# A change to a kernel

A Trainium2 kernel in Tile. Each change is traced through the code before it is run; then its result is given, and at the end why.

## The inputs

From the reference program:

~~~python
D_MODEL = 1024
BATCH = 1
SEQ = 512
DEPTH = 1
DEC_BATCH = 8
DEC_SEQ = 1
PAST_LEN = 1024
PAGE_SIZE = 128
A_HEADS = 4
A_HEAD_DIM = 64
A_QK_DIM = 2 * A_HEAD_DIM
A_V_DIM = 2 * A_HEAD_DIM
A_WIDTH = A_HEADS * A_V_DIM
R_HEAD = 64
R_HEADS = 8
R_WIDTH = R_HEADS * R_HEAD
R_LORA_W = 64
R_LORA_A = 64
R_LORA_G = 128
R_SHIFT_W = 3 * R_WIDTH + R_LORA_W + R_LORA_A + R_LORA_G
D_FF = -(-8 * D_MODEL // (3 * 256)) * 256
OFF_Q = 0
OFF_K = OFF_Q + A_HEADS * A_QK_DIM
OFF_V = OFF_K + A_HEADS * A_QK_DIM
OFF_R = OFF_V + A_WIDTH
OFF_G = OFF_R + R_SHIFT_W
IN_WIDTH = OFF_G + 2 * D_MODEL
Q_BLOCK = 128
NORM_EPS = 1e-6
GN_EPS = 64e-5
kernel_name = "griffin_diffattn_rwkv7_swiglu_step"
_first_inputs = setup_inputs
_narrow_inputs = setup_inputs
~~~

## The kernel

This version passes the check below. Parts that the changes do not touch are left out, as marked.

~~~python
import math
from contextlib import ExitStack
import numpy as np
import concourse.bass as bass
import concourse.tile as tile
from concourse import mybir
F32 = mybir.dt.float32
F32R = mybir.dt.float32r
I32 = mybir.dt.int32
AF = mybir.ActivationFunctionType
ALU = mybir.AluOpType
AX = mybir.AxisListType
PSUM = bass.MemoryType.PSUM
DRAM = bass.MemoryType.DRAM
D = 1024
T = 520
TP = 512
# ... lines 18 to 25 left out
NPOOL = 80
# ... lines 27 to 30 left out
NEG = -1.0e30
# ... lines 32 to 41 left out
CC = {"eps": 0, "gneps": 1, "ln256": 2, "slope": 3, "nslope": 4, "c0": 5, "c1": 6}
# ... lines 43 to 46 left out
def host_consts():
    f = np.float32
    p = np.arange(128)
    c = {}
    c["ident"] = np.eye(128, dtype=f)
    c["ones"] = np.ones((128, 128), f)
    c["blk"] = (p[:, None] // 64 == p[None, :] // 64).astype(f)
    s, t = p[:, None], p[None, :]
    same = s // C == t // C
    excl = (same & (s < t)).astype(f)
    incl = (same & (s <= t)).astype(f)
    tri = np.stack([excl.reshape(128, 4, C), incl.reshape(128, 4, C)], axis=2)
    c["tri"] = np.ascontiguousarray(tri.reshape(128, 256))
    r, q, r2 = p % 32, np.arange(64) // 32, np.arange(64) % 32
# ... lines 61 to 75 stand in the diff
    sv = (pb[:, None, None] == np.arange(8)[None, None, :]) & (ph[:, None, None] == np.arange(4)[None, :, None])
    c["selv"] = sv.astype(f).reshape(128, 32)
    cc = np.zeros((128, NCC), f)
    cc[:, 0] = EPS
    cc[:, 1] = GN_EPS
    cc[:, 2] = 8 * math.log(2.0)
    hh = (p // 2) % 4
    cc[:, 3] = np.array(SLOPE)[hh]
    cc[:, 4] = -np.array(SLOPE)[hh]
    cc[:, 5] = (p % 2 == 0)
# ... lines 86 to 97 stand in the diff
        'snq': 2076,
        'solve': 1848,
        'srwkv': 1570,
        'ak': 3233,
        'snew': 1650,
        'V0': 616,
        'V1': 626,
        'V2': 636,
# ... lines 106 to 119 left out
 'W': {'gate0': 'p',
# ... lines 121 to 133 left out
       'gate8': 'p',
       'gate9': 'p',
       'k': 'd',
       'lora': 'd',
       'prep0': 'p',
       'prep1': 'p',
       'prep2': 'p',
       'prep3': 'p',
# ... lines 142 to 148 stand in the diff
 'raw': 2,
# ... lines 150 to 156 stand in the diff
 'SC': 1}
def body(ctx, tc, A):
    nc = tc.nc
    act, dve, pool, pe, sp = nc.scalar, nc.vector, nc.gpsimd, nc.tensor, nc.sync
    cst = ctx.enter_context(tc.tile_pool(name="cst", bufs=1))
    wp = ctx.enter_context(tc.tile_pool(name="wp", bufs=2))
    xp = ctx.enter_context(tc.tile_pool(name="xp", bufs=1))
    dp = ctx.enter_context(tc.tile_pool(name="dp", bufs=1, space=DRAM))
    p1 = ExitStack()
    psp = p1.enter_context(tc.tile_pool(name="psp", bufs=1, space=PSUM))
    c1 = p1.enter_context(tc.tile_pool(name="c1", bufs=1))
    wk = p1.enter_context(tc.tile_pool(name="wk", bufs=1))
    wload_eng = [dve]
    def Q4(st, name):
        return wk.tile([128, 1040], F32, tag="Q4", bufs=BUFS["Q4"], name=name)
    def T2(st, name, dt=F32):
        return wk.tile([128, T], dt, tag="T2" + st, bufs=BUFS["T2" + st], name=name)
    def SM(st, name, shape, bufs=2):
        return wk.tile(list(shape), F32, tag="sm" + st + name, bufs=bufs, name=name)
    def PS(st):
        return psp.tile([128, 512], F32, tag="S" + st, bufs=BUFS["S" + st], name="ps" + st)
    def PS32(st):
        return PS(st)[:, :32].rearrange("p (h b) -> p h b", h=4)
    def dram(name, shape):
        return dp.tile(shape, F32, name=name)
    gd = dram("gd", [128, 32, 32])
    bkd = dram("bkd", [8, 128, 512])
    vtd = dram("vtd", [512, 512])
    wrd = dram("wrd", [8, 128, 4, 128])
    bvd = dram("bvd", [128, 4, 520])
    td = dram("td", [128, 32, 32])
# ... lines 188 to 194 stand in the diff
        a = A[name]
        t = pool_.tile([rows] + list(a.shape[1:]), F32, name="c_" + name)
        sp.dma_start(out=t, in_=a)
        return t
    def tload(st, name, rows=128):
        t = T2(st, "c_" + name)[0:rows, :TP]
        sp.dma_start(out=t, in_=A[name])
        return t
    with tc.high_priority():
        PVT = load(cst, "pv")
        CCT = load(cst, "cc")
        ONES = load(cst, "ones")
    RSTD = cst.tile([128, T], F32, name="RSTD")
# ... lines 208 to 212 left out
    def bc(ap, n):
        return ap.unsqueeze(2).to_broadcast([ap.shape[0], ap.shape[1], n])
    def wload(src, ncol):
        eng = wload_eng[0]
        with tc.high_priority():
            raw = wp.tile([128, 1024], F32, tag="raw", bufs=BUFS["raw"], name="raw")
            sp.dma_start(out=raw[:, :ncol], in_=src)
            r = []
            for o in range(0, ncol, 512):
                n = min(512, ncol - o)
                hi = wp.tile([128, 512], F32R, tag="whi", bufs=BUFS["w"], name="whi")
                act.copy(out=hi[:, :n], in_=raw[:, o:o + n])
                lo = wp.tile([128, 512], F32R, tag="wlo", bufs=BUFS["w"], name="wlo")
                eng.tensor_tensor(out=lo[:, :n], in0=raw[:, o:o + n], in1=hi.bitcast(F32)[:, :n], op=ALU.subtract)
                r += [(hi[:, i:i + 128], lo[:, i:i + 128]) for i in range(0, n, 128)]
        return r
    HALF = [slice(0, HF), slice(HF, T)]
    def dense_half(ps, wts, xhl, c, first=True, last=True):
        n = len(wts)
        for k in range(n):
            whi, wlo = wts[k]
            xhi, xlo = xhl[k]
# ... lines 235 to 237 left out
    first = list(PLAN["FIRST"])
    def PD():
        if first:
            return PS(first.pop(0))[:, :HF]
        return psp.tile([128, 512], F32, tag="D", bufs=BUFS["D"], name="psD")[:, :HF]
    def dense(wts, xhl, evac):
        for c in HALF:
            ps = PD()
            dense_half(ps, wts, xhl, c)
            with tc.high_priority():
                evac(ps, c)
    def split(src, hi, lo, scale=None):
        if scale is None:
            act.copy(out=hi, in_=src)
            dve.tensor_tensor(out=lo, in0=src, in1=hi.bitcast(F32), op=ALU.subtract)
        else:
            act.activation(out=hi, in_=src, func=AF.Copy, scale=scale)
            dve.scalar_tensor_tensor(out=lo, in0=src, scalar=scale, in1=hi.bitcast(F32), op0=ALU.mult, op1=ALU.subtract)
# ... lines 256 to 268 left out
    def rsq(out, t, in_, n, eps):
        if eps is None:
            lut(out=out, in_=in_, func=AF.Ln, scale=65536.0)
            lut(out=out, in_=out, func=AF.Exp, scale=-0.5, bias=cc("ln256")[0:out.shape[0]])
        else:
            lut(out=out, in_=in_, func=AF.Ln, scale=1.0 / n, bias=cc(eps)[0:out.shape[0]])
            lut(out=out, in_=out, func=AF.Exp, scale=-0.5)
# ... lines 276 to 278 left out
        else:
            dve.scalar_tensor_tensor(out=t, in0=in_, scalar=float(n * EPSV[eps]), in1=t, op0=ALU.add, op1=ALU.mult)
        dve.scalar_tensor_tensor(out=out, in0=t, scalar=-3.0 * n, in1=out, op0=ALU.add, op1=ALU.mult)
# ... lines 282 to 285 left out
    X = xp.tile([128, 8, 2 * T], F32R, tag="X", name="X")
    XHI, XLO = X[:, :, :T], X[:, :, T:]
    xhl = [(XHI[:, k, :], XLO[:, k, :]) for k in range(8)]
    early = {}
    def x_stage():
# ... lines 291 to 294 left out
        for k in range(8):
# ... lines 296 to 298 left out
            if k == PLAN["PRE"]:
                early[24] = wload(A["w_in"][24], 1024)
# ... lines 301 to 303 left out
            if k:
                dve.tensor_tensor(out=xa, in0=xa, in1=sq, op=ALU.add)
        for c in HALF:
            ps = PS("A")[:, :HF]
            pe.matmul(out=ps, lhsT=ONES, rhs=xa[:, c], start=True, stop=True)
            rsq(RSTD[:, c], T2("A", "rt")[:, :HF], ps, D, "eps")
    x_stage()
    BLK = load(c1, "blk")
    IDENT = load(c1, "ident")
# ... lines 313 to 337 left out
    def lora():
# ... lines 339 to 352 left out
        ps = PS("R")
        pe.matmul(out=ps[0:8, :], lhsT=th[0:65, TP:T], rhs=W2A, start=True, stop=True)
        lut(out=sgs[0:8, :TP], in_=ps[0:8, :], func=AF.Sigmoid)
        for hp in range(4):
# ... lines 357 to 360 left out
        ps = PS32("R")
        for hp in range(4):
# ... lines 363 to 369 left out
    DT = c1.tile([128, 16, 4], F32, name="DT")
# ... lines 371 to 375 left out
    def prep(hp):
        tiles = []
# ... lines 378 to 385 left out
        for q in range(2):
# ... lines 387 to 390 left out
            lut(out=e, in_=ps.rearrange("p g x -> p (g x)"), func=AF.Exp, scale=-CDEC)
            lut(out=e3[:, q * 256:(q + 1) * 256].rearrange("p (c t) -> p c t", t=C),
                in_=ps.rearrange("p g (c i t) -> p (g c) i t", c=4, i=2)[:, :, 1, :], func=AF.Exp, scale=CDEC)
            e = e.rearrange("p (c i t) -> p c i t", i=2, t=C)
            act.copy(out=DT[:, 8 * q:8 * q + 8, hp], in_=e[:, :, 1, C - 1])
            e12.append(e)
        inv, nt = T2("R", "kinv")[:, :TP], T2("R", "knt")[:, :TP]
        act.activation(out=nt, in_=kv, func=AF.Square, scale=pv("k_k", hp))
        ps = PS("R")
# ... lines 400 to 407 left out
        dve.tensor_scalar(out=kp, in0=a, scalar1=pv("k_a", hp), scalar2=OKA[:, hp:hp + 1], op0=ALU.mult, op1=ALU.add)
# ... lines 409 to 423 left out
        for h2 in range(2):
            r0, h = 64 * h2, 2 * hp + h2
            ps = PS("R").rearrange("p (a c) -> p a c", a=8)
            for p in range(8):
                for e in range(2):
                    c = slice(64 * e, 64 * e + 64)
                    pe.matmul(out=ps[c, PI(p), :], lhsT=bkp[p // 4][r0:r0 + 64, p % 4, c], rhs=arp[p // 4][r0:r0 + 64, p % 4, c],
                              start=True, stop=True)
            dve.tensor_tensor(out=G[:, h], in0=ps, in1=MASKG.unsqueeze(1).to_broadcast([128, 8, 64]), op=ALU.mult)
            for e in range(2):
                act.dma_start(out=gd.rearrange("(e p h) s t -> e h s p t", e=2, h=8)[e, h], in_=G[64 * e:64 * e + 32, h, :, 0:32])
        yield
        ac = T2("R", "ac")[:, :TP]
        for q in range(2):
            pool.tensor_tensor(out=bks[q], in0=bks[q], in1=bc(DT[:, 8 * q:8 * q + 8, hp], 64), op=ALU.mult)
            act.dma_start(out=wrd[4 * q:4 * q + 4, :, hp, :].rearrange("a p c -> p a c"), in_=arp[q])
            act.copy(out=ac[:, q * 256:(q + 1) * 256].rearrange("p (c t) -> p c t", t=C), in_=ars[q][:, :, 0, :])
        ps = PS("R")
        for g in range(4):
            pe.transpose(out=ps[:, g * 128:(g + 1) * 128], in_=ac[:, g * 128:(g + 1) * 128], identity=IDENT)
        act.copy(out=AT[:, :, hp * 128:(hp + 1) * 128], in_=ps.rearrange("p (g c) -> p g c", g=4))
        for q in range(2):
            ps = PS("R")
            for i in range(4):
                pe.transpose(out=ps[:, i * 128:(i + 1) * 128], in_=bkp[q][:, i, :], identity=IDENT)
            t = T2("R", "bst")[:, :TP]
            act.copy(out=t, in_=ps)
            act.dma_start(out=bkd[4 * q:4 * q + 4, :, hp * 128:(hp + 1) * 128].rearrange("a p c -> p a c"),
                          in_=t.rearrange("p (a c) -> p a c", a=4))
        ps = PS("R")
        for g in range(4):
            pe.transpose(out=ps[:, g * 128:(g + 1) * 128], in_=vv[:, g * 128:(g + 1) * 128], identity=IDENT)
        t = T2("R", "vst")[:, :TP]
        act.copy(out=t, in_=ps)
        act.dma_start(out=vtd[:, hp * 128:(hp + 1) * 128].rearrange("(a p) c -> p a c", p=128), in_=t.rearrange("p (a c) -> p a c", a=4))
        dve.scalar_tensor_tensor(out=kp, in0=rv, scalar=pv("r_k", hp), in1=kp, op0=ALU.mult, op1=ALU.mult)
        ps = PS("R")
# ... lines 461 to 463 left out
    SV = c1.tile([128, 5, 64], F32, name="SV")
    SVV = c1.tile([128, 32], F32, name="SVV")
    def sample_vec():
        kS, rS, vS = KRV[:, 0], KRV[:, 1], KRV[:, 2]
        vec = SM("R", "vec", [128, 4, 5, NB], 1)
        def s32(name):
            return SM("R", name, [128, 4, NB], 1)
        kks, ksq = s32("kks"), s32("ksq")
        dve.tensor_tensor(out=kks, in0=kS, in1=bc(pv("k_k", 0, 4), NB), op=ALU.mult)
        act.activation(out=ksq, in_=kks, func=AF.Square)
        ps = PS32("R")
# ... lines 475 to 481 left out
        dve.tensor_tensor(out=kks, in0=aS, in1=bc(pv("k_a", 0, 4), NB), op=ALU.mult)
        dve.tensor_tensor(out=kks, in0=kks, in1=bc(OKA, NB), op=ALU.add)
# ... lines 484 to 486 left out
        dve.tensor_tensor(out=ksq, in0=rS, in1=bc(pv("r_k", 0, 4), NB), op=ALU.mult)
        dve.tensor_tensor(out=ksq, in0=ksq, in1=vec[:, :, 2, :], op=ALU.mult)
        ps = PS32("R")
# ... lines 490 to 493 left out
        ps = PS("R")
        for hp in range(4):
            pe.transpose(out=ps[0:40, hp * 128:(hp + 1) * 128], in_=vec[:, hp, :, :], identity=IDENT)
        svt = T2("R", "svt")
        act.copy(out=svt[0:40, :TP], in_=ps[0:40, :])
        act.dma_start(out=sd, in_=svt[0:40, :TP])
        sdv = sd.rearrange("(v b) (h j) -> (b h) v j", b=8, j=64)
        sdi = sd.rearrange("(v b) (h i j) -> v i (b h) j", b=8, i=2, j=32)
        for i in range(2):
# ... lines 503 to 511 stand in the diff
        rr = Q4("R", "rr")[:, :1024]
        pool.memset(rr, 0.0)
        pool.memset(rr[:, 0:1024:33], 1.0)
        rr = rr.rearrange("p (s t) -> p s t", t=C)
        tmpr = Q4("R", "tmpr")
        for s in range(C - 1):
            n, m = s + 1, C - 1 - s
            tv = tmpr[:, :n * m].rearrange("p (a b) -> p a b", b=m)
            dve.tensor_tensor(out=tv, in0=rr[:, 0:n, s:s + 1].to_broadcast([128, n, m]),
                              in1=au[:, s:s + 1, s + 1:C].to_broadcast([128, n, m]), op=ALU.mult)
            dve.tensor_tensor(out=rr[:, 0:n, s + 1:C], in0=rr[:, 0:n, s + 1:C], in1=tv, op=ALU.add)
        act.dma_start(out=td, in_=rr)
        for e in range(2):
            for pp in range(2):
                r0 = 32 * (2 * pp + e)
                u0 = 64 * e + 32 * pp
                act.dma_start(out=TT[r0:r0 + 32].rearrange("s g h t -> s (g h) t"), in_=td[u0:u0 + 32].rearrange("u s t -> s u t"))
    YBN = []
    GNW = scaled("gn_w", 4, -1.0 / 128)
    def gnorm(y, rows, c0):
        yv = y[0:rows, :TP].rearrange("p (h i) -> p h i", i=64)
        mean = SM("R", "gmean", [128, 8])
        dve.tensor_reduce(out=mean[0:rows], in_=yv, axis=AX.X, op=ALU.add)
        act.mul(out=mean[0:rows], in_=mean[0:rows], mul=1.0 / 64)
        dve.tensor_tensor(out=yv, in0=yv, in1=bc(mean[0:rows], 64), op=ALU.subtract)
        sq = wk.tile([128, TP], F32, tag="gsq", bufs=1, name="gsq")[0:rows]
        act.activation(out=sq, in_=y[0:rows, :TP], func=AF.Square)
        var = SM("R", "gvar", [128, 8])
        dve.tensor_reduce(out=var[0:rows], in_=sq.rearrange("p (h i) -> p h i", i=64), axis=AX.X, op=ALU.add)
        rs, nt = SM("R", "grs", [128, 8]), SM("R", "gnt", [128, 8])
        rsq(rs[0:rows], nt[0:rows], var[0:rows], 64.0, "gneps")
        dve.tensor_tensor(out=yv, in0=yv, in1=bc(rs[0:rows], 64), op=ALU.mult)
        ps = PS("R")
        for hp in range(4):
            pe.transpose(out=ps[:, hp * 128:hp * 128 + rows], in_=y[0:rows, hp * 128:(hp + 1) * 128], identity=IDENT[0:rows, 0:rows])
        for hp in range(4):
            dve.tensor_scalar(out=YBN[hp][:, c0:c0 + rows], in0=ps[:, hp * 128:hp * 128 + rows], scalar1=GNW[:, hp:hp + 1],
                              scalar2=pv("gn_b", hp), op0=ALU.mult, op1=ALU.add)
    def sample_rwkv():
        sa, ysr = SM("R", "sa", [128, 32], 1), SM("R", "ysr", [128, 32], 1)
        def vb(i):
            return SV[:, i:i + 1, :].to_broadcast([128, 8, 64])
        for q in range(4):
            c = slice(8 * q, 8 * q + 8)
            S = T2("R", "S")[:, :TP].rearrange("p (i j) -> p i j", j=64)
            tmp = T2("R", "Stmp")[:, :TP].rearrange("p (i j) -> p i j", j=64)
            act.dma_start(out=S, in_=A["wkv"][:, c, :])
            pool.tensor_tensor(out=tmp, in0=S, in1=vb(0), op=ALU.mult)
            dve.tensor_reduce(out=sa[:, c], in_=tmp, axis=AX.X, op=ALU.add)
            pool.tensor_tensor(out=S, in0=S, in1=vb(4), op=ALU.mult)
            pool.tensor_tensor(out=tmp, in0=bc(sa[:, c], 64), in1=vb(1), op=ALU.mult)
            pool.tensor_tensor(out=S, in0=S, in1=tmp, op=ALU.add)
            pool.tensor_tensor(out=tmp, in0=bc(SVV[:, c], 64), in1=vb(2), op=ALU.mult)
            pool.tensor_tensor(out=S, in0=S, in1=tmp, op=ALU.add)
            act.dma_start(out=A["o_wkvs"][:, c, :], in_=S)
            pool.tensor_tensor(out=tmp, in0=S, in1=vb(3), op=ALU.mult)
            dve.tensor_reduce(out=ysr[:, c], in_=tmp, axis=AX.X, op=ALU.add)
        act.dma_start(out=yd, in_=ysr)
        ys = wk.tile([128, TP], F32, tag="yg", bufs=2, name="ys")
# ... lines 571 to 574 left out
    st = {}
    def scan_ak(g):
        uvs = []
        ps = PS("R")
        for pp in range(2):
# ... lines 580 to 582 left out
            for e in range(2):
                k = slice(64 * e + 32, 64 * e + 64)
                act.dma_start(out=uv[k, :TP], in_=vtd[p * 64 + e * 32:p * 64 + e * 32 + 32, :])
            for h in range(8):
                for e in range(2):
                    k, o = slice(64 * e + 32, 64 * e + 64), 32 * (2 * pp + e)
                    pe.matmul(out=ps[o:o + 32, h * 64:h * 64 + 64], lhsT=G[k, h, PI(p), 0:32], rhs=uv[k, h * 64:h * 64 + 64],
                              start=True, stop=True)
        ak = T2("R", "ak")[:, :TP]
        act.copy(out=ak, in_=ps)
        return ak, uvs
    def scan_u0(g, ak):
        ps = PS("R")
        for h in range(8):
            for cc4 in range(4):
                k = slice(32 * cc4, 32 * cc4 + 32)
                pe.matmul(out=ps[k, h * 64:h * 64 + 64], lhsT=TT[k, g, h, :], rhs=ak[k, h * 64:h * 64 + 64], start=True, stop=True)
        u0 = T2("R", "u0")[:, :TP]
        act.copy(out=u0, in_=ps)
        return u0
    def scan_w(p):
# ... lines 604 to 618 stand in the diff
        b0 = 64 * pp
        if pp == 0:
            st["y"] = wk.tile([128, TP], F32, tag="yg", bufs=2, name="yg")
        yg = st["y"]
        for e in range(2):
            c = 2 * p + e
            r0, w0 = 64 * e, 32 * (2 * pp + e)
# ... lines 626 to 633 stand in the diff
            else:
                dve.tensor_copy(out=uv[r0:r0 + 32, :TP], in_=u0[w0:w0 + 32, :])
                pool.memset(yg[0:32, :], 0.0)
            ps = PS("C")[:, :256].rearrange("p (h x) -> p h x", h=4)
            for h in range(8):
                j0 = 64 * (h % 2)
# ... lines 640 to 657 stand in the diff
        yg = st["y"]
        ps = PS("R")
        for h in range(8):
            for e in range(2):
                k, o = slice(64 * e, 64 * e + 64), b0 + 32 * e
                pe.matmul(out=ps[o:o + 32, h * 64:h * 64 + 64], lhsT=G[k, h, PI(p), 32:64], rhs=uv[k, h * 64:h * 64 + 64],
                          start=True, stop=True)
        yr = yg[b0:b0 + 64, :TP]
        dve.tensor_tensor(out=yr, in0=ps[b0:b0 + 64, :], in1=yr, op=ALU.add)
# ... lines 667 to 675 stand in the diff
    def qk_proj(lst, n0, h, gain, xs, nm):
        x = T2("A", nm)
        lst.append(x)
        proj(n0 + h, x)
        pool.tensor_copy(out=xs[:, h, :], in_=x[:, TP:])
        y, t = T2("A", "qsq")[:, :TP], T2("A", "qnt")[:, :TP]
        act.activation(out=t, in_=x[:, :TP], func=AF.Square)
        ps = PS("A")
# ... lines 684 to 686 left out
    def qk_norm_s(x, gain):
        y, t = SM("A", "s32", [128, 4, NB]), SM("A", "t32", [128, 4, NB])
        act.activation(out=t, in_=x, func=AF.Square)
        ps = PS32("A")
# ... lines 691 to 694 left out
    GQ = c1.tile([128, 4], F32, name="GQ")
# ... lines 696 to 702 left out
    CF = c1.tile([128, 2], F32, name="CF")
    CFS = c1.tile([128, 1], F32, name="CFS")
    GO = c1.tile([128, 1], F32, name="GO")
    def lam():
        LV = T2("A", "lamv")[:, :256].rearrange("p (a b c) -> p a b c", a=2, b=2)
        act.dma_start(out=LV, in_=A["lamv"])
        lp = SM("A", "lp", [128, 2, 64], 1)
        dve.tensor_tensor(out=lp, in0=LV[:, :, 0, :], in1=LV[:, :, 1, :], op=ALU.mult)
        ls = SM("A", "ls", [128, 2], 1)
        dve.tensor_reduce(out=ls, in_=lp, axis=AX.X, op=ALU.add)
        lut(out=ls, in_=ls, func=AF.Exp)
        dve.tensor_tensor(out=CF[:, 1:2], in0=ls[:, 1:2], in1=ls[:, 0:1], op=ALU.subtract)
        dve.tensor_scalar(out=CF[:, 1:2], in0=CF[:, 1:2], scalar1=-LAM0, scalar2=None, op0=ALU.add)
        dve.memset(CF[:, 0:1], 1.0)
        dve.scalar_tensor_tensor(out=CFS, in0=cc("c1"), scalar=CF[:, 1:2], in1=cc("c0"), op0=ALU.mult, op1=ALU.add)
# ... lines 718 to 725 left out
    def v_proj(h):
# ... lines 727 to 729 left out
        ps = PS("A")
        for kb in range(4):
            pe.transpose(out=ps[:, kb * 128:(kb + 1) * 128], in_=vh[:, kb * 128:(kb + 1) * 128], identity=IDENT)
        VT.append(T2("A", "VT")[:, :TP])
        act.copy(out=VT[h], in_=ps)
        ps = PS("A")
        pe.transpose(out=ps[0:8, 0:128], in_=vh[:, TP:], identity=IDENT)
        act.copy(out=vs[:, h * 128:(h + 1) * 128], in_=ps[0:8, 0:128])
    def attn(h):
        ot = T2("A", "ot")[:, :TP]
        for qt in range(4):
            n = 128 * (qt + 1)
            mx = SM("A", "mx", [128, 2])
            zz = SM("A", "zz", [128, 2])
            es = []
            for c in range(2):
                ps = PS("A")
# ... lines 747 to 749 left out
                dve.tensor_tensor_reduce(out=e[:, :n], in0=ps[:, :n], in1=st["abase"][:, 512 - n:512], scale=1.0, scalar=-3.0e38,
                                         op0=ALU.add, op1=ALU.max, accum_out=mx[:, c:c + 1])
                es.append(e)
            nb = SM("A", "nb", [128, 2])
            act.mul(out=nb, in_=mx, mul=-SLOPE[h])
            for c in range(2):
                lut(out=es[c][:, :n], in_=es[c][:, :n], func=AF.Exp, scale=SLOPE[h], bias=nb[:, c:c + 1],
                               accum_out=zz[:, c:c + 1])
            dve.reciprocal(out=zz, in_=zz)
            dve.tensor_tensor(out=zz, in0=zz, in1=CF, op=ALU.mult)
            act.activation(out=es[0][:, :n], in_=es[0][:, :n], func=AF.Copy, scale=zz[:, 0:1])
            dve.scalar_tensor_tensor(out=es[0][:, :n], in0=es[1][:, :n], scalar=zz[:, 1:2], in1=es[0][:, :n], op0=ALU.mult, op1=ALU.add)
            ps = PS("A")
            for kb in range(qt + 1):
                pe.transpose(out=ps[:, kb * 128:(kb + 1) * 128], in_=es[0][:, kb * 128:(kb + 1) * 128], identity=IDENT)
            act.copy(out=es[1][:, :n], in_=ps[:, :n])
            ps = PS("A")
            for kb in range(qt + 1):
                pe.matmul(out=ps[:, :128], lhsT=VT[h][:, kb * 128:(kb + 1) * 128], rhs=es[1][:, kb * 128:(kb + 1) * 128],
                          start=(kb == 0), stop=(kb == qt))
            act.copy(out=ot[:, qt * 128:(qt + 1) * 128], in_=ps[:, :128])
            yield
# ... lines 772 to 785 stand in the diff
        return nc.values_load(PTAB[0:1, i:i + 1], engines={mybir.EngineType.SP}, min_val=0, max_val=NPOOL - 1,
                              skip_runtime_bounds_check_because="the page table holds page numbers of the pool")
    def load_pages(src, b, pg, nm):
        t = Q4("B", nm)[:, :1024].rearrange("p (a c) -> p a c", a=2)
        for i in range(2):
# ... lines 791 to 837 stand in the diff
        lut(out=ss, in_=ss, func=AF.Exp, scale=cc("slope")[0:64], bias=nbs[:, 0:1], accum_out=nbs[:, 1:2])
        dve.reciprocal(out=nbs[:, 1:2], in_=nbs[:, 1:2])
        dve.tensor_tensor(out=nbs[:, 1:2], in0=nbs[:, 1:2], in1=CFS[0:64], op=ALU.mult)
        dve.tensor_scalar(out=ss, in0=ss, scalar1=nbs[:, 1:2], scalar2=None, op0=ALU.mult)
        ps = PS("B")
        for pg in range(8):
            pe.matmul(out=ps[:, pg * 32:(pg + 1) * 32], lhsT=ss[:, pg * 128:(pg + 1) * 128], rhs=SEL, start=True, stop=True)
        pe.matmul(out=ps[0:8, 256:288], lhsT=ss[:, 1024:1032], rhs=SEL, start=True, stop=True)
        ptm = []
        for pg in range(8):
            if pg % 2 == 0:
                pt2 = T2("A", "ptm")[:, :TP].rearrange("p (a b c) -> p a b c", a=2, b=8)
            ptm.append(pt2[:, pg % 2])
            dve.tensor_tensor(out=ptm[pg], in0=ps[:, pg * 32:(pg + 1) * 32].unsqueeze(1).to_broadcast([128, 8, 32]),
                              in1=BMASK.rearrange("p (b c) -> p b c", b=8), op=ALU.mult)
        pn = SM("A", "pn", [8, 32], 1)
        dve.tensor_copy(out=pn, in_=ps[0:8, 256:288])
        return ptm, pn
    def sample_v(b, O, ptm):
        for pg in range(0, 8, 2):
            vt = load_pages(A["cache_v"], b, pg, "vt")
            for i in range(2):
                q = 32 * ((pg + i) % 4)
                pe.matmul(out=O[q:q + 32, :], lhsT=ptm[pg + i][:, b, :], rhs=vt[:, i, :],
                          start=(b == 0 and pg < 4), stop=(b == 7 and pg >= 4 and q > 0))
            yield
    def sample_out(O, pn, vs):
        SELV = load(c1, "selv")
        pe.matmul(out=O[0:32, :], lhsT=pn, rhs=vs, start=False, stop=True)
        os_ = T2("A", "os")[:, :TP]
        act.copy(out=os_, in_=O)
        ps = PS32("B")
        for h in range(4):
            pe.matmul(out=ps[:, h, :], lhsT=os_[:, h * 128:(h + 1) * 128], rhs=SELV[:, h * 8:(h + 1) * 8], start=True, stop=True)
        oS = SM("A", "oS", [128, 4, NB], 1)
        act.copy(out=oS, in_=ps)
        return oS
    def attn_final(oS):
        y, t = SM("A", "s32", [128, 4, NB]), SM("A", "t32", [128, 4, NB])
        act.activation(out=t, in_=oS, func=AF.Square)
        ps = PS32("B")
# ... lines 879 to 884 left out
    def rwkv_out():
        G2 = tload("R", "g2")
        gps = SM("R", "gps", [128, 4, NB], 1)
        ps = PS32("R")
        for hp in range(4):
            pe.matmul(out=ps[:, hp, :], lhsT=G2[:, hp * 128:(hp + 1) * 128], rhs=SGX[:, TP:], start=True, stop=True)
        act.copy(out=gps, in_=ps)
        for hp in range(4):
            bv = T2("R", "bvl")
            act.dma_start(out=bv, in_=bvd[:, hp, :])
            ps = PS("R")
            pe.matmul(out=ps, lhsT=G2[:, hp * 128:(hp + 1) * 128], rhs=SGX[:, :TP], start=True, stop=True)
            YHI.append(T2("R", "YHI", F32R))
            YLO.append(T2("R", "YLO", F32R))
            dve.tensor_tensor(out=bv, in0=YBN[hp], in1=bv, op=ALU.add)
            dve.tensor_tensor(out=bv[:, :TP], in0=bv[:, :TP], in1=ps, op=ALU.mult)
            dve.tensor_tensor(out=bv[:, TP:], in0=bv[:, TP:], in1=gps[:, hp, :], op=ALU.mult)
# ... lines 902 to 908 stand in the diff
            pass
    lst = {}
    def seg_lora():
        lora()
    def seg_prep(hp):
        run(prep(hp))
    def seg_svec():
        sample_vec()
    def seg_solve():
        solve()
        for hp in range(4):
# ... lines 920 to 922 left out
    def seg_ak():
        lst["ak"] = scan_ak(0)
    def seg_scan():
        ak, uvs = lst["ak"]
        nxt = scan_w(0), scan_u0(0, ak), uvs
        for p in range(8):
            g, pp = p // 2, p % 2
            (bt, wr), u0, uvs = nxt
            if p < 7:
                w = scan_w(p + 1)
                if pp == 1:
                    ak, uvs2 = scan_ak(g + 1)
                    nxt = w, scan_u0(g + 1, ak), uvs2
                else:
                    nxt = w, u0, uvs
            with tc.high_priority():
                scan_chain(p, bt, wr, uvs[pp], u0)
            scan_post(p, uvs[pp])
    def seg_q():
        for h in range(4):
            qk_proj(qT, 0, h, gq, QS, "qT")
        qk_norm_s(QS, gq)
    def seg_k():
        for h in range(4):
            qk_proj(kA, 4, h, gk, KS, "kA")
            act.dma_start(out=A["o_k"][:, h, :TP], in_=kA[h][:, :TP])
        qk_norm_s(KS, gk)
        act.dma_start(out=A["o_k"][:, :, TP:], in_=KS)
# ... lines 951 to 971 stand in the diff
    def seg_sout():
        lst["oS"] = sample_out(lst["O"], lst["pn"], vs)
    def seg_fin():
        attn_final(lst["oS"])
    def seg_rout():
        rwkv_out()
    def seg_gate(n):
        gates(n)
    for nm in PLAN["ORD"]:
        base = PLAN["PR"].get(nm)
        wload_eng[0] = {"p": pool, "d": dve}[PLAN["W"].get(nm, "d")]
        m = nm.rstrip("0123456789")
        f = locals()["seg_" + m]
        args = (int(nm[len(m):]),) if m != nm else ()
# ... lines 986 to 990 left out
    wload_eng[0] = {"p": pool, "d": dve}[PLAN["W"]["pab"]]
    M = xp.tile([128, 8, 2 * T], F32R, tag="X", name="M")
    ohl = list(zip(OHI, OLO))
    yhl = list(zip(YHI, YLO))
    table(SIGM)
    for n in range(8):
        wts = wload(A["w_pab"][n], 1024)
        ga, gb = T2("R", "ga"), T2("R", "gb")
# ... lines 999 to 1005 stand in the diff
                dve.tensor_tensor(out=gg[:, c], in0=ps, in1=gg[:, c], op=ALU.mult)
            return evac
        dense(wts[:4], ohl, evg(ga))
        dense(wts[4:], yhl, evg(gb))
        dve.tensor_tensor(out=ga, in0=ga, in1=gb, op=ALU.add)
        split(ga, M[:, n, :T], M[:, n, T:])
    p1.close()
# ... lines 1013 to 1024 left out
    def dense3(ps, wts, x, k0=0, nk=8):
# ... lines 1026 to 1033 left out
    WH = [(slice(0, WA), 0, slice(0, WA)), (slice(WA, T), 1, slice(0, T - WA))]
    WL = [(slice(0, WB), 1, slice(T - WA, WA)), (slice(WB, T), 2, slice(0, WC))]
    def add(ps, dst, parts):
        for c, i, w in parts:
            dve.tensor_tensor(out=dst[:, c], in0=ps[:, i, w], in1=dst[:, c], op=ALU.add)
    for n in range(8):
        xt = FT("xr")
        sp.dma_start(out=xt, in_=A["xT"][:, n, :])
        ps = PW()
        dense3(ps, wload(A["w_out"][n], 1024), M)
        with tc.high_priority():
            add(ps, xt, WH + WL)
# ... lines 1046 to 1048 left out
        if n > 0:
            dve.tensor_tensor(out=acc, in0=acc, in1=sq, op=ALU.add)
        split(xt, F[:, n, :T], F[:, n, T:], gf[:, n:n + 1])
    table(LNEXP)
    for c in HALF:
        ps = pf.tile([128, 512], F32, tag="N", bufs=2, name="psN")[:, :HF]
        pe.matmul(out=ps, lhsT=ONES, rhs=acc[:, c], start=True, stop=True)
        rsq(RSTD[:, c], FT("rt")[:, :HF], ps, D, "eps")
    table("silu_and_others")
    for n in range(NF):
        gt, ut = FT("gt2"), FT("ut")
        def column(w, dst):
            ps = PW()
            dense3(ps, wload(w[n], 1024), F)
            with tc.high_priority():
                for c, i, w in WL:
                    act.copy(out=dst[:, c], in_=ps[:, i, w])
                add(ps, dst, WH)
                dve.tensor_tensor(out=dst, in0=dst, in1=RSTD, op=ALU.mult)
        column(A["w_gate"], gt)
        lut(out=gt, in_=gt, func=AF.Silu)
        column(A["w_up"], ut)
        dve.tensor_tensor(out=ut, in0=ut, in1=gt, op=ALU.mult)
        split(ut, HH[:, n, :T], HH[:, n, T:])
    for n in range(8):
        xt = FT("xr2")
        sp.dma_start(out=xt, in_=x1d[:, n, :])
        ps = PW()
        k0 = 0
        for m in (8, 8, 6):
            dense3(ps, wload(A["w_down"][n, :, k0 * 128:(k0 + m) * 128], m * 128), HH, k0, NF)
            k0 += m
        add(ps, xt, WL + WH)
        for c, _, _ in WH:
            sp.dma_start(out=A["o_y"][:, n, c], in_=xt[:, c])
def host_inputs(inp):
    f = np.asarray
    c = host_consts()
    def cm(a, n):
        return f(a).reshape(n, 128).T
    def wt(w, kt):
        k, n = w.shape
        return w.reshape(kt, 128, n // 128, 128).transpose(2, 1, 0, 3).reshape(n // 128, 128, kt * 128)
    x = np.concatenate([f(inp["x_prompt"]).reshape(TP, D), f(inp["x_sample"]).reshape(NB, D)], 0)
    c["xT"] = x.T.reshape(8, 128, T).transpose(1, 0, 2)
    c["w_in"] = wt(f(inp["w_in"])[0], 8)
    c["w_pab"] = np.concatenate([wt(f(inp["w_pa"])[0], 4), wt(f(inp["w_pb"])[0], 4)], 2)
    c["w_out"] = wt(f(inp["w_out"])[0], 8)
    c["w_gate"] = wt(f(inp["w_gate"])[0], 8)
    c["w_up"] = wt(f(inp["w_up"])[0], 8)
    c["w_down"] = wt(f(inp["w_down"])[0], NF)
    tw = lambda a: np.concatenate([f(a).reshape(64, 1)] * 2, 0)
    c["pv"] = np.concatenate([cm(inp["norm_mix"], 8), cm(inp["norm_ffn"], 8), cm(inp["shift_mu"], 14), cm(inp["a0"], 4),
                              cm(inp["k_k"], 4), cm(inp["k_a"], 4), cm(inp["r_k"], 4), cm(inp["gn_w"], 4), cm(inp["gn_b"], 4),
                              tw(inp["q_gain"]), tw(inp["k_gain"]), cm(inp["attn_out_gain"], 1)], 1)
    lam = np.stack([f(inp[n]).reshape(64) for n in ("lambda_q1", "lambda_k1", "lambda_q2", "lambda_k2")]).reshape(1, 2, 2, 64)
    c["lamv"] = np.broadcast_to(lam, (128, 2, 2, 64))
    c["w2a"] = np.concatenate([f(inp["w2"])[0], f(inp["w0"]).reshape(1, 512)], 0)
    a2 = f(inp["a2"])[0]
    c["a2p"] = np.concatenate([a2, a2], 0)
# ... lines 1109 to 1115 stand in the diff
OUTS = {"o_y": (128, 8, T), "o_k": (128, 4, T), "o_v": (128, 4, T), "o_wkvp": (128, 4, 64), "o_shift": (128, 14, 9),
        "o_wkvs": (128, 32, 64)}
def host_outputs(r):
    y = r["o_y"].transpose(2, 1, 0).reshape(T, D)
    def kv(a):
        a = a.transpose(2, 1, 0)
        return a[:TP].reshape(1, 1, TP, H, 128).copy(), a[TP:].reshape(1, NB, 1, H, 128).copy()
    kp, ks = kv(r["o_k"])
    vp, vs = kv(r["o_v"])
    wp = r["o_wkvp"].reshape(2, 64, 4, 64).transpose(2, 0, 3, 1).reshape(1, 1, RH, 64, 64).copy()
    sh = r["o_shift"].transpose(2, 1, 0).reshape(9, 1792)
    ws = r["o_wkvs"].reshape(2, NB, RH, 32, 64).transpose(1, 2, 0, 3, 4).reshape(1, NB, RH, 64, 64).copy()
    return (y[:TP].reshape(1, TP, D).copy(), y[TP:].reshape(NB, 1, D).copy(), kp, vp, wp, sh[0].reshape(1, 1, 1792).copy(),
            ks, vs, ws, sh[1:].reshape(1, NB, 1792).copy())
# ... lines 1130 to 1134 left out
    A = {n: nc.dram_tensor(n, a.shape, mybir.dt.from_np(a.dtype), kind="ExternalInput").ap() for n, a in arrays.items()}
    for n, s in OUTS.items():
        A[n] = nc.dram_tensor(n, s, F32, kind="ExternalOutput").ap()
# ... lines 1138 to 1142 left out
~~~

## The check

Each version is built for the chip and then run in the instruction-level simulator with its race detector on. The run must end, and the outputs must be finite and agree with the reference within bounds. A version can fail by a data race, a semaphore race, a deadlock, NaN or inf, wrong values, a read of memory that it has not written, or a refusal by the build. The simulator fills memory that was never written with NaN and refuses most reads of bytes that still belong to an earlier tile. Tile gives a tile its slot at its first write; tiles of one tag take their slots in the order in which the code first writes them, while other ready work may be reordered; a deadlock over slots is found when the kernel is built.

## Change 1, to the kernel above

~~~diff
--- before.py
+++ after.py
@@ -61,15 +61,13 @@
     c["maskg"] = np.where(q[None, :] == 0, r[:, None] < r2[None, :], r[:, None] <= r2[None, :]).astype(f)
     u = np.arange(512)[None, :] - 384
     c["abase"] = np.where(u <= p[:, None], -(p[:, None] - u), NEG).astype(f)
+    b, h = np.arange(64) // 8, (np.arange(64) // 2) % 4
     sb = np.zeros((64, 1032), f)
     sb[:, :1024] = -(1024 - np.arange(1024))[None, :]
+    sb[:, 1024:] = np.where(b[:, None] == np.arange(8)[None, :], 0.0, NEG)
     c["sbias"] = sb
-    b, h = np.arange(64) // 8, (np.arange(64) // 2) % 4
     bh = b * 4 + h
     c["sel"] = (bh[:, None] == np.arange(32)[None, :]).astype(f)
-    dm = (np.arange(8)[:, None] == b[None, :]).astype(f)
-    c["dmask"] = dm
-    c["dneg"] = ((1 - dm) * NEG).astype(f)
     m = (np.arange(8)[:, None] == (np.arange(32) // 4)[None, :]).astype(f).reshape(1, 256)
     c["bmask"] = np.ascontiguousarray(np.broadcast_to(m, (128, 256)))
     pb, ph = (p % 32) // 4, p % 4
@@ -86,12 +84,11 @@
     cc[:, 6] = (p % 2 == 1)
     c["cc"] = cc
     return c
-PLAN = {'ORD': ['lora', 'q', 'snq', 'prep0', 'prep1', 'prep2', 'prep3', 'svec', 'solve', 'srwkv', 'k', 'K7', 'v', 'ak',
-         'snew', 'attn0', 'attn1', 'K2', 'K1', 'attn2', 'K3', 'K0', 'K4', 'K5', 'K6', 'soft', 'V0', 'V1', 'scan',
+PLAN = {'ORD': ['lora', 'q', 'snq', 'prep0', 'prep1', 'prep2', 'prep3', 'svec', 'solve', 'srwkv', 'k', 'snew', 'K0', 'v', 'ak',
+         'attn0', 'attn1', 'K1', 'K2', 'attn2', 'K3', 'K4', 'K5', 'K6', 'K7', 'soft', 'V0', 'V1', 'scan',
          'V2', 'attn3', 'V3', 'gate14', 'gate2', 'V4', 'V5', 'V6', 'V7', 'sout', 'gate3', 'gate0', 'gate4', 'gate5',
          'gate6', 'gate7', 'gate9', 'gate10', 'gate8', 'gate1', 'gate13', 'gate11', 'gate12', 'gate15', 'fin',
          'rout'],
- 'KE': 'ppppppppppppppppdppppppppppdpppp',
  'FIRST': 'RRCB',
  'PRE': 1,
  'PR': {'lora': 3298,
@@ -142,7 +139,7 @@
        'q': 'p',
        'v': 'p',
        'pab': 'd'}}
-BUFS = {'Q4': 5,
+BUFS = {'Q4': 4,
  'T2R': 13,
  'T2A': 16,
  'T2D': 2,
@@ -150,7 +147,6 @@
  'w': 2,
  'D': 2,
  'pc': 2,
- 'T2B': 1,
  'SR': 2,
  'SA': 2,
  'SB': 1,
@@ -188,7 +184,6 @@
     sd = dram("sd", [40, 512])
     wd = dram("wd", [8, 512])
     yd = dram("yd", [128, 32])
-    qd = dram("qd", [8, 512])
     gad = dram("gad", [16, 128, 520])
     x1d = dram("x1d", [128, 8, 520])
     def load(pool_, name, rows=128):
@@ -503,9 +498,11 @@
             act.dma_start(out=SV[64 * i:64 * i + 64, 0:4, :], in_=sdv[:, 0:4, :])
             act.dma_start(out=SV[64 * i:64 * i + 64, 4, :], in_=wd.rearrange("b (h j) -> (b h) j", j=64))
             act.dma_start(out=SVV[64 * i:64 * i + 64, :], in_=sdi[4, i])
-    STB = [c1.tile([128, 4, 128], F32, name=f"STB{i}") for i in range(2)]
-    for t in STB:
-        pool.memset(t, 0.0)
+    STB = [c1.tile([128, 4, 64], F32, name=f"STB{i}") for i in range(2)]
+    WZ = [c1.tile([128, 2, 4, 2, 2, 32], F32, name=f"WZ{i}") for i in range(2)]
+    for t in WZ:
+        for i in range(2):
+            pool.memset(t[64 * (1 - i):64 * (1 - i) + 64, i], 0.0)
     def solve():
         au = Q4("R", "au")[:, :1024].rearrange("p (s t) -> p s t", t=C)
         act.dma_start(out=au, in_=gd)
@@ -604,15 +601,19 @@
         g, pp = p // 2, p % 2
         bt = T2("R", "bt")
         act.dma_start(out=bt[:, :TP], in_=bkd[p])
-        wr = T2("R", "wr")[:, :TP].rearrange("p (h e i t) -> p h e i t", h=4, e=2, i=2)
-        act.dma_start(out=wr.rearrange("p h e i t -> p h (e i t)"), in_=wrd[p])
+        wr = WZ[p % 2]
+        for i in range(2):
+            q = slice(64 * i, 64 * i + 64)
+            act.dma_start(out=wr[q, i].rearrange("p h e i t -> p h (e i t)"), in_=wrd[p, q])
         for e in range(2):
             k = slice(32 * (2 * pp + e), 32 * (2 * pp + e) + 32)
             ps = PS("R")[:, :128].rearrange("p (h x) -> p h x", h=4)
             for h in range(8):
                 o = 64 * (h % 2)
                 pe.matmul(out=ps[o:o + 64, h // 2, :], lhsT=AT[k, g, h * 64:h * 64 + 64], rhs=TT[k, g, h, :], start=True, stop=True)
-            act.copy(out=wr[:, :, e, 0, :], in_=ps)
+            for i in range(2):
+                q = slice(64 * i, 64 * i + 64)
+                act.copy(out=wr[q, i, :, e, 0, :], in_=ps[q])
         return bt, wr
     def scan_chain(p, bt, wr, uv, u0):
         pp = p % 2
@@ -626,8 +627,8 @@
             if c > 0:
                 old = st["S"]
                 sc = PS("C")
-                for hp in range(4):
-                    pe.matmul(out=sc[r0:r0 + 64, hp * 128:hp * 128 + 128], lhsT=wr[:, hp, e, :, :], rhs=old[:, hp, :],
+                for h in range(8):
+                    pe.matmul(out=sc[r0:r0 + 64, h * 64:h * 64 + 64], lhsT=wr[:, h % 2, h // 2, e, :, :], rhs=old[:, h // 2, :],
                               start=True, stop=True)
                 dve.tensor_tensor(out=uv[r0:r0 + 32, :TP], in0=sc[r0:r0 + 32, :], in1=u0[w0:w0 + 32, :], op=ALU.add)
                 act.copy(out=yg[b0 + 32 * e:b0 + 32 * e + 32, :TP], in_=sc[r0 + 32:r0 + 64, :])
@@ -640,18 +641,14 @@
                 pe.matmul(out=ps[j0:j0 + 64, h // 2, :], lhsT=bt[r0:r0 + 64, h * 64:h * 64 + 64],
                           rhs=uv[r0:r0 + 64, h * 64:h * 64 + 64], start=True, stop=True)
             new = STB[c % 2]
-            for i in range(2):
-                q = slice(64 * i, 64 * i + 64)
-                if c > 0:
-                    dve.tensor_tensor(out=new[q, :, q], in0=ps[q], in1=st["SD"][q], op=ALU.add)
-                else:
-                    dve.tensor_copy(out=new[q, :, q], in_=ps[q])
+            if c > 0:
+                dve.tensor_tensor(out=new, in0=ps, in1=st["SD"], op=ALU.add)
+            else:
+                dve.tensor_copy(out=new, in_=ps)
             st["S"] = new
             if c < 15:
                 SD = SM("R", "SD", [128, 4, 64])
-                for i in range(2):
-                    q = slice(64 * i, 64 * i + 64)
-                    dve.tensor_tensor(out=SD[q], in0=new[q, :, q], in1=bc(DT[q, c + 1, :], 64), op=ALU.mult)
+                dve.tensor_tensor(out=SD, in0=new, in1=bc(DT[:, c + 1, :], 64), op=ALU.mult)
                 st["SD"] = SD
     def scan_post(p, uv):
         g, b0 = p // 2, 64 * (p % 2)
@@ -667,9 +664,7 @@
         if p % 2 == 1:
             gnorm(yg, 128, g * 128)
         if p == 7:
-            for i in range(2):
-                q = slice(64 * i, 64 * i + 64)
-                act.dma_start(out=A["o_wkvp"][q], in_=st["S"][q, :, q])
+            act.dma_start(out=A["o_wkvp"], in_=st["S"])
     qT, kA = [], []
     QS = c1.tile([128, 4, NB], F32, name="QS")
     KS = c1.tile([128, 4, NB], F32, name="KS")
@@ -772,14 +767,9 @@
         OHI.append(T2("A", "OHI", F32R))
         OLO.append(T2("A", "OLO", F32R))
         onorm(ot, OHI[h][:, :TP], OLO[h][:, :TP], T2("A", "osq")[:, :TP], T2("A", "ont")[:, :TP], PS("A"))
-    def tokmajor(x, nm):
-        ps = PS("A")
-        for h in range(4):
-            pe.transpose(out=ps[0:8, h * 128:(h + 1) * 128], in_=x[:, h, :], identity=IDENT)
-        t = T2("A", nm)[0:8, :TP]
-        act.copy(out=t, in_=ps[0:8, :])
-        return t
-    SCT = c1.tile([128, 8, 64], F32, name="SCT")
+    QBF = c1.tile([128, 1056], F32, name="QB")
+    pool.memset(QBF, 0.0)
+    QB = QBF[:, :1024].rearrange("p (b h m) -> p b h m", b=8, h=4)
     PTAB = c1.tile([1, 64], I32, name="PTAB")
     act.dma_start(out=PTAB, in_=A["page_table"])
     def page(i):
@@ -791,47 +781,46 @@
             v = page(b * 8 + pg + i)
             sp.dma_start(out=t[:, i, :], in_=src[bass.ds(v, 1)].rearrange("o p c -> (o p) c"))
         return t
-    def sample_k(b):
-        qb = T2("B", "qb")[:, :TP]
-        act.dma_start(out=qb, in_=qd[b:b + 1, :].to_broadcast([128, TP]))
-        for pg in range(0, 8, 2):
-            kt = load_pages(A["cache_k"], b, pg, "kt")
-            pr = Q4("B", "pr")[:, :1024]
-            {"p": pool, "d": dve}[PLAN["KE"][b * 4 + pg // 2]].tensor_tensor(out=pr.rearrange("p (a c) -> p a c", a=2), in0=kt,
-                               in1=qb.unsqueeze(1).to_broadcast([128, 2, TP]), op=ALU.mult)
-            dve.tensor_reduce(out=SCT[:, pg:pg + 2, b * 8:b * 8 + 8], in_=pr.rearrange("p (a c d) -> p a c d", a=2, d=64),
-                              axis=AX.X, op=ALU.add)
-            yield
-    def sample_new(qs):
-        ks = tokmajor(KS, "ks")
-        DMASK = load(c1, "dmask", 8)
-        DNEG = load(c1, "dneg", 8)
-        dve.tensor_tensor(out=ks, in0=qs, in1=ks, op=ALU.mult)
-        s8 = SM("A", "s8", [8, 8], 1)
-        dve.tensor_reduce(out=s8, in_=ks.rearrange("p (c d) -> p c d", d=64), axis=AX.X, op=ALU.add)
-        sne = SM("A", "sne", [8, 64], 1)
-        dve.tensor_tensor(out=sne.rearrange("p (b c) -> p b c", b=8), in0=s8.unsqueeze(1).to_broadcast([8, 8, 8]),
-                          in1=DMASK.rearrange("p (b c) -> p b c", b=8), op=ALU.mult)
-        dve.tensor_tensor(out=sne, in0=sne, in1=DNEG, op=ALU.add)
-        return sne
-    def sample_soft(sne):
+    def sample_q():
+        for g in range(2):
+            d = QBF[:, 512 * g:512 * g + 544].rearrange("p (b h x) -> p b h x", b=4, h=4)
+            for c in range(2):
+                r = slice(64 * c, 64 * c + 64)
+                dve.tensor_copy(out=d[r, :, :, c], in_=QS[r, :, 4 * g:4 * g + 4].rearrange("p h b -> p b h"))
+    BORD = [0, 4, 1, 5, 2, 6, 3, 7]
+    def sample_k(n):
+        if n % 4 == 0:
+            st["sk"] = PS("B")
+        ps, o = st["sk"], 256 * (n // 2 % 2)
+        for b in BORD[4 * (n % 2):4 * (n % 2) + 4]:
+            kt = load_pages(A["cache_k"], b, 2 * (n // 2), "kt").rearrange("p a (h t) -> p a h t", h=4)
+            r = 32 * (b // 4)
+            for h in range(4):
+                pe.matmul(out=ps[r:r + 32, o:o + 256].rearrange("p (a t) -> p a t", a=2), lhsT=QB[:, b, h, :], rhs=kt[:, :, h, :],
+                          start=(b % 4 == 0 and h == 0), stop=(b % 4 == 3 and h == 3))
+        if n % 4 == 3:
+            sample_row(n // 4, ps, 512)
+    def sample_row(i, ps, n):
+        c = slice(512 * i, 512 * i + n)
+        dve.tensor_tensor_reduce(out=st["ss"][:, c], in0=ps[0:64, :n], in1=st["sbias"][:, c], scale=1.0, scalar=-3.0e38,
+                                 op0=ALU.add, op1=ALU.max, accum_out=st["m3"][:, i:i + 1])
+    def sample_rows():
+        t = wk.tile([128, 1032], F32, tag="ss", name="ss")
+        st["ss"], st["sbias"] = t[0:64], t[64:128]
+        act.dma_start(out=st["sbias"], in_=A["sbias"])
+        st["m3"] = SM("A", "m3", [64, 4], 1)
+    def sample_new():
+        ps = PS("B")
+        for b in BORD:
+            r = 32 * (b // 4)
+            for h in range(4):
+                pe.matmul(out=ps[r:r + 32, 0:8], lhsT=QB[:, b, h, :], rhs=KS[:, h, :],
+                          start=(b % 4 == 0 and h == 0), stop=(b % 4 == 3 and h == 3))
+        sample_row(2, ps, 8)
+    def sample_soft():
         SEL = load(c1, "sel", 64)
         BMASK = load(c1, "bmask")
-        sbias = Q4("B", "sbias")[0:64, :1032]
-        act.dma_start(out=sbias, in_=A["sbias"])
-        ss = Q4("B", "ss")[0:64, :1032]
-        m3 = SM("A", "m3", [64, 4], 1)
-        for half in range(3):
-            ps = PS("B")
-            if half < 2:
-                n = 512
-                for i in range(4):
-                    pe.transpose(out=ps[0:64, i * 128:(i + 1) * 128], in_=SCT[:, half * 4 + i, :], identity=IDENT)
-            else:
-                n = 8
-                pe.transpose(out=ps[0:64, 0:8], in_=sne, identity=IDENT[0:8, 0:8])
-            dve.tensor_tensor_reduce(out=ss[:, half * 512:half * 512 + n], in0=ps[0:64, :n], in1=sbias[:, half * 512:half * 512 + n],
-                                     scale=1.0, scalar=-3.0e38, op0=ALU.add, op1=ALU.max, accum_out=m3[:, half:half + 1])
+        ss, m3 = st["ss"], st["m3"]
         dve.tensor_reduce(out=m3[:, 3:4], in_=m3[:, 0:3], axis=AX.X, op=ALU.max)
         nbs = SM("A", "nbs", [64, 2], 1)
         dve.tensor_tensor(out=nbs[:, 0:1], in0=m3[:, 3:4], in1=cc("nslope")[0:64], op=ALU.mult)
@@ -902,7 +891,7 @@
             split(bv, YHI[hp], YLO[hp])
     def gates(n):
         gt = wk.tile([128, T + 8], F32, tag="pc", bufs=BUFS["pc"], name="gt")[:, :T]
-        dense(wload(A["w_in"][26 + n], 1024), xhl, lambda ps, c: act.copy(out=gt[:, c], in_=ps))
+        dense(wload(A["w_in"][26 + n], 1024), xhl, lambda ps, c: dve.tensor_tensor(out=gt[:, c], in0=ps, in1=RSTD[:, c], op=ALU.mult))
         act.dma_start(out=gad[n], in_=gt)
     def run(gen):
         for _ in gen or ():
@@ -951,21 +940,21 @@
     VT = []
     vs = c1.tile([8, 512], F32, name="vs")
     def seg_snq():
-        lst["qs"] = tokmajor(QS, "qs")
-        act.dma_start(out=qd, in_=lst["qs"])
+        sample_q()
+        sample_rows()
     def seg_snew():
-        lst["sne"] = sample_new(lst["qs"])
+        sample_new()
     def seg_v():
         for h in range(4):
             v_proj(h)
         lam()
         st["abase"] = load(c1, "abase")
     def seg_K(b):
-        run(sample_k(b))
+        sample_k(b)
     def seg_attn(h):
         run(attn(h))
     def seg_soft():
-        lst["ptm"], lst["pn"] = sample_soft(lst["sne"])
+        lst["ptm"], lst["pn"] = sample_soft()
         lst["O"] = PS("B")
     def seg_V(b):
         run(sample_v(b, lst["O"], lst["ptm"]))
@@ -999,7 +988,6 @@
         sp.dma_start(out=ga, in_=gad[n])
         sp.dma_start(out=gb, in_=gad[8 + n])
         for gg in (ga, gb):
-            pool.tensor_tensor(out=gg, in0=gg, in1=RSTD, op=ALU.mult)
             lut(out=gg, in_=gg, func=AF.Sigmoid)
         def evg(gg):
             def evac(ps, c):
@@ -1109,7 +1097,7 @@
     c["g2"] = f(inp["g2"])[0]
     c["shs"] = f(inp["state_shift"])[0].reshape(NB, 14, 128).transpose(2, 1, 0)
     c["wkv"] = f(inp["state_wkv"])[0].reshape(64, 2, 32, 64).transpose(1, 0, 2, 3).reshape(128, 32, 64)
-    c["cache_k"] = f(inp["cache_k"])[0].reshape(NPOOL, 128, 512)
+    c["cache_k"] = f(inp["cache_k"])[0].transpose(0, 3, 2, 1).reshape(NPOOL, 128, 512)
     c["cache_v"] = f(inp["cache_v"])[0].reshape(NPOOL, 128, 512)
     c["page_table"] = f(inp["page_table"]).reshape(1, 64)
     return {n: np.ascontiguousarray(a) for n, a in c.items()}
~~~

### Trace

1. Hunks in order.
   - Host: `sbias` columns 1024:1032 get the batch mask; `dmask` and `dneg` go.
   - `PLAN`: K0 to K7 now run in order, `snew` moves before K0, and `KE` goes. `BUFS`: Q4 goes from 5 to 4 and `T2B` goes.
   - DRAM `qd` goes.
   - `STB` shrinks to [128,4,64]; two `WZ` tiles arrive with half memsets.
   - `scan_w`, `scan_chain` and the `o_wkvp` store use the new layouts.
   - `tokmajor` and `SCT` go; `QBF`/`QB` arrive.
   - `sample_k` and `sample_new` use TensorE into tag `SB`; `ss` and `sbias` share one tile of tag "ss".
   - `gates` multiplies by `RSTD` in the evacuation; the later Pool multiply goes.
   - Segment functions change, and `cache_k` is transposed on the host.

2. `sbias`: `b` is now defined before its use. `b[:, None] == np.arange(8)[None, :]` is [64,8], matching columns 1024:1032. Own batch gets 0 and others `NEG`, the role of `DMASK` and `DNEG` before. `sel` still uses b*4+h.

3. Does the diagonal view of `QBF` hit the right columns? `d` starts at 512g and has strides 136, 34, 1. Element (b,h,c) is 512g+136b+34h+c. `QB` needs row m=8b+2h+c at 512g+128b+32h+m, the same number. First: 0. Middle, g=1, b=1, h=2, c=1: 512+136+68+1=717, and by `QB` 512+128+64+13=717. Last: 512+408+102+1=1023. The g=1 view ends at 1056, the tile's width. `pool.memset(QBF, 0.0)` covers every other column first. Component c sits on partitions 64c to 64c+63, source and destination alike. `QS` is normalised in `seg_q`, before `snq`.

4. Keys. `transpose(0, 3, 2, 1)` gives (page, dim, head, token), so a column is h*128+t, as `"p a (h t)"` reads it. The reference's shape is not printed; the output function's `H, 128` agrees with a head axis before a dim axis. A batch's page pair is `2 * (n // 2)`: n=0 takes pages 0 and 1 for batches 0,4,1,5; n=1 the same pages for 2,6,3,7; n=7 takes pages 6 and 7. The output has 2*128 columns at o=0 or 256. Half i=n//4 holds 512 keys. Each key is covered once.

5. Do the start flags destroy partial sums? The Trainium skill's PSUM page says a first matmul clears bits of the bank on the quadrants it writes, leaving data. At n=0, b=0,h=0 starts quadrant 0 and b=4,h=0 starts quadrant 1. The other 30 matmuls add, and n=1 ends with b=3 and b=7, h=3. At n=2 the new start clears bits for columns 0:256 too, but that sum is complete and its bytes stay. No two groups in one quadrant are open together. The read of `ps[0:64, :512]` finds all columns written.

6. Tag `SB` has one slot. `snew` takes it, and its `sample_row(2, ps, 8)` releases it. K0 takes it, K3 reads it; K4 takes it, K7 reads it; then `soft` and `O`. No printed segment between K0 and K3 calls `PS("B")`. The `PR` priorities are partly left out; slots follow code order, so an older priority cannot invert this.

7. `sample_row`: in0 is PSUM partitions 0 to 63, in1 is SBUF partitions 64 to 127, out is SBUF 0 to 63. Is the start mismatch refused or a hang? The Trainium skill's VectorE page confines both rules to instructions with two SBUF inputs; here only one is SBUF. The kept add of `sc[r0:...]` with `u0[w0:...]` is the same kind of mix. The DMA fills all 1032 columns of `sbias`. `ss` columns 0:512, 512:1024 and 1024:1032 and `m3` columns 0, 1, 2 are written before `sample_soft` reads them.

8. `sample_new`: `KS` is finished in `seg_k`, which precedes `snew`. Each quadrant has one group of 16 matmuls over 8 columns. Other batches' products are finite and get -1e30 added, so the exp gives 0.

9. `WZ`: memsets clear slot 0 on partitions 64:128 and slot 1 on 0:64. The DMA writes `wr[q, i]` from `wrd[p, q]`, both [64,4,128], and the copies replace the i=0 part for e=0,1. All bytes are written. For h=5, `wr[:, 1, 2, e]` has zeros on the lower half and the odd head on the upper; `old[:, 2, :]` has the even head below and the odd above. The product is the odd head, to columns 320:384, the old layout. The zeros meet finite state.

10. Reuse: at p=0 `scan_w(1)` writes WZ[1] while chain 0 reads WZ[0]. At p=3 `scan_w(4)` writes WZ[0], whose last reader, chain 2, is already in code. At p=7 nothing is loaded. Tile orders these by dependency.

11. `STB`: c=0 copies all [128,4,64] from `ps`, so no memset is needed. c=1 writes the other buffer, adding SD = S0*DT[:,1]. c=15 writes STB[1] and makes no SD. `o_wkvp` is (128,4,64), the tile's shape; the store follows chain 7.

12. `gates`: for each half `gt[:, c] = ps*RSTD[:, c]`, equal widths, one PSUM input and one SBUF input. `gad` then holds scaled gates and the sigmoid applies directly: the same function. `RSTD` is finished in `x_stage` and rewritten only in the FFN.

13. Q4 at 4: `solve` holds `au`, `rr` and `tmpr`, three. `pr`, and the Q4 forms of `sbias` and `ss`, are gone. `load_pages` tiles are released by matmuls. Parts of `prep` are left out. No printed `T2("B", ...)` remains.

14. Space per partition: WZ +8192, QBF +4224, ss +4128; Q4 -4160, T2B -2080, SCT -2048, STB -2048, masks and smalls about -800: net near +5400 bytes. The full total cannot be formed, as several tiles and counts are left out; this is the open risk.

15. The riskiest new access is the shared PSUM bank of `sample_k`, closed by `start=(b % 4 == 0 and h == 0)` with the `BORD` order, which finishes one column group before the next begins. No fault follows from the printed lines, so a pass is forecast, with space and unseen Q4 uses as the doubt.

Verdict before the run: it passes the check (chance of passing: 82 in 100).

### Result

The version passed the check.

## Why change 1 passed

A near version failed with a data race:

~~~text
PsumBankConflict: PSUM bank conflict (core 0): PE WRITE(psC_4009) and the earlier PE WRITE(psC_4009) both use PSUM bank 4, partitions 64-95, and nothing orders them: the earlier instruction is PE instruction #2122 and engine PE is only synchronized with PE instructions through #2114. PSUM collision: two Tensor Engine matmuls from different row tiles (stationary operands at SBUF partitions 0 and 64, tiling mode 64x64) write the same PSUM bank quadrant (partitions 64-127 and 64-127) without ordering. The PE array runs different row tiles of one tiling mode concurrently; on trn2 this is NRT error 1004 (PSUM_COLLISION) at 4 or more fp32 columns per matmul and silently wrong sums at 1-2 columns.
[cut]
~~~

From that version to this one (the hunks that bear on the fault; one other is left out):

~~~diff
--- before.py
+++ after.py
@@ -500,4 +500,8 @@
             act.dma_start(out=SVV[64 * i:64 * i + 64, :], in_=sdi[4, i])
     STB = [c1.tile([128, 4, 64], F32, name=f"STB{i}") for i in range(2)]
+    WZ = [c1.tile([128, 2, 4, 2, 2, 32], F32, name=f"WZ{i}") for i in range(2)]
+    for t in WZ:
+        for i in range(2):
+            pool.memset(t[64 * (1 - i):64 * (1 - i) + 64, i], 0.0)
     def solve():
         au = Q4("R", "au")[:, :1024].rearrange("p (s t) -> p s t", t=C)
@@ -598,6 +602,8 @@
         bt = T2("R", "bt")
         act.dma_start(out=bt[:, :TP], in_=bkd[p])
-        wr = T2("R", "wr")[:, :TP].rearrange("p (h e i t) -> p h e i t", h=4, e=2, i=2)
-        act.dma_start(out=wr.rearrange("p h e i t -> p h (e i t)"), in_=wrd[p])
+        wr = WZ[p % 2]
+        for i in range(2):
+            q = slice(64 * i, 64 * i + 64)
+            act.dma_start(out=wr[q, i].rearrange("p h e i t -> p h (e i t)"), in_=wrd[p, q])
         for e in range(2):
             k = slice(32 * (2 * pp + e), 32 * (2 * pp + e) + 32)
@@ -606,5 +612,7 @@
                 o = 64 * (h % 2)
                 pe.matmul(out=ps[o:o + 64, h // 2, :], lhsT=AT[k, g, h * 64:h * 64 + 64], rhs=TT[k, g, h, :], start=True, stop=True)
-            act.copy(out=wr[:, :, e, 0, :], in_=ps)
+            for i in range(2):
+                q = slice(64 * i, 64 * i + 64)
+                act.copy(out=wr[q, i, :, e, 0, :], in_=ps[q])
         return bt, wr
     def scan_chain(p, bt, wr, uv, u0):
@@ -621,7 +629,6 @@
                 sc = PS("C")
                 for h in range(8):
-                    j0 = 64 * (h % 2)
-                    pe.matmul(out=sc[r0:r0 + 64, h * 64:h * 64 + 64], lhsT=wr[j0:j0 + 64, h // 2, e, :, :],
-                              rhs=old[j0:j0 + 64, h // 2, :], start=True, stop=True)
+                    pe.matmul(out=sc[r0:r0 + 64, h * 64:h * 64 + 64], lhsT=wr[:, h % 2, h // 2, e, :, :], rhs=old[:, h // 2, :],
+                              start=True, stop=True)
                 dve.tensor_tensor(out=uv[r0:r0 + 32, :TP], in0=sc[r0:r0 + 32, :], in1=u0[w0:w0 + 32, :], op=ALU.add)
                 act.copy(out=yg[b0 + 32 * e:b0 + 32 * e + 32, :TP], in_=sc[r0 + 32:r0 + 64, :])
~~~

The easiest place to break was the state product in `scan_chain`, which now fills two quadrants of one bank (64 partitions) with eight per-head matmuls into `sc[r0:r0 + 64, ...]`. The near version took each head's operands from `wr[j0:j0 + 64, ...]` and `old[j0:j0 + 64, ...]` with `j0 = 64 * (h % 2)`. Successive heads then came from SBUF partitions 0 and 64, two row tiles in 64x64 mode, writing the same quadrants. The message names this: stationary operands at partitions 0 and 64, output partitions 64-127, bank 4, tile `psC_4009`. The instruction ids do not identify the heads, but these are the `PS("C")` matmuls that differ.

In the passing version `lhsT=wr[:, h % 2, h // 2, e, :, :]` and `rhs=old[:, h // 2, :]` span all 128 partitions, so every head uses the same full-height row tile. The `WZ` memsets zero the half belonging to the other head, so the long contraction adds nothing. The version before the change was protected by full-height operands too, with the zeros in `STB`.

The rule comes from the message and the Trainium skill's PSUM page: different row tiles of one tiling mode may not write one bank and quadrant at once, and queue order between TensorE instructions does not prevent it.

On a chip. No chip run of this version is shown, and a pass in the simulator leaves that open.

The trace in hindsight. The forecast was right, but no step tested row tiles. Step 9 proved the zero-padded values and never asked why the operands must be full height; step 15 called `sample_k` the riskiest access, "closed by" its start flags and order. There, too, `QB[:, b, h, :]` spans all 128 partitions, which the step omits.

Step 8 says the exp "gives 0" for other batches: right, since -1e30 dominates.

Step 14's listed terms sum to 16544 - 11136 = +5408, matching "near +5400"; the total rested on left-out lines. Step 13 left unseen Q4 uses open. The pass settles both doubts at the build, and the key layout guessed in step 4 in the simulator.

To carry over. When a matmul is split per head into one PSUM bank and quadrant, compare the SBUF start partitions and heights of all its stationary operands: halves at 0 and 64 are different row tiles, and TensorE queue order does not keep their writes apart.
